# A change to a kernel

A Trainium2 kernel in raw Bass. Each change is traced through the code before it is run; then its result is given, and at the end why.

## The inputs

From the reference program:

~~~python
D_MODEL = 2048
BATCH = 1
SEQ = 256
DEPTH = 2
N_MIXERS = 2
PLE_DIM = 256
CONV_K = 31
FFN_CONV_K = 3
D_FF = 5632
DIFF_HEAD_DIM = 128
DIFF_HEADS = D_MODEL // (2 * DIFF_HEAD_DIM)
Q_BLOCK = 128
N_CONV_LAYERS = (DEPTH + 1) // 2
N_ATTN_LAYERS = DEPTH // 2
RMS_EPS = 1e-6
LN_EPS = 1e-5
MASK_VALUE = -1e30
kernel_name = "hybrid_conformer_conv_diff_attn_convffn"
_drawn_inputs = setup_inputs
def setup_inputs(seed: int = 0) -> dict:
    key = jax.random.key(seed)
    ks = jax.random.split(key, 32)
    D, F, dh = D_MODEL, D_FF, DIFF_HEAD_DIM
    na, nb = N_CONV_LAYERS, N_ATTN_LAYERS
    nrm = lambda k, shape, s: jax.random.normal(k, shape, jnp.float32) * s
    gain = lambda k, shape: 1.0 + 0.05 * jax.random.normal(k, shape, jnp.float32)
    return {
        "x": nrm(ks[0], (BATCH, SEQ, D), 1.0),
        "p": nrm(ks[1], (DEPTH, BATCH, SEQ, PLE_DIM), 1.0),
        "pre_mix_g": gain(ks[2], (DEPTH, D)),
        "post_mix_g": gain(ks[3], (DEPTH, D)),
        "conv_w_pw1": nrm(ks[4], (na, D, 2 * D), D ** -0.5),
        "conv_b_pw1": nrm(ks[5], (na, 2 * D), 0.02),
        "conv_w_dw": nrm(ks[6], (na, CONV_K, D), CONV_K ** -0.5),
        "conv_b_dw": nrm(ks[7], (na, D), 0.02),
        "conv_ln_g": gain(ks[8], (na, D)),
        "conv_ln_b": nrm(ks[9], (na, D), 0.02),
        "conv_w_pw2": nrm(ks[10], (na, D, D), D ** -0.5),
        "conv_b_pw2": nrm(ks[11], (na, D), 0.02),
        "attn_w_qkv": nrm(ks[12], (nb, D, 3 * D), D ** -0.5),
        "attn_lambda_q1": nrm(ks[13], (nb, dh), 0.1),
        "attn_lambda_k1": nrm(ks[14], (nb, dh), 0.1),
        "attn_lambda_q2": nrm(ks[15], (nb, dh), 0.1),
        "attn_lambda_k2": nrm(ks[16], (nb, dh), 0.1),
        "attn_subln_g": gain(ks[17], (nb, 2 * dh)),
        "attn_w_o": nrm(ks[18], (nb, D, D), D ** -0.5),
        "pre_ffn_g": gain(ks[19], (DEPTH, D)),
        "post_ffn_g": gain(ks[20], (DEPTH, D)),
        "ffn_w_in": nrm(ks[21], (DEPTH, D, 2 * F), D ** -0.5),
        "ffn_w_dw": nrm(ks[22], (DEPTH, FFN_CONV_K, 2 * F), FFN_CONV_K ** -0.5),
        "ffn_w_out": nrm(ks[23], (DEPTH, F, D), F ** -0.5),
        "ple_pre_g": gain(ks[24], (DEPTH, D)),
        "ple_w_gate": nrm(ks[25], (DEPTH, D, D), D ** -0.5),
        "ple_b_gate": nrm(ks[26], (DEPTH, D), 0.02),
        "ple_w_proj": nrm(ks[27], (DEPTH, PLE_DIM, D), PLE_DIM ** -0.5),
        "ple_post_g": gain(ks[28], (DEPTH, D)),
    }
def setup_inputs(seed=0):
    import zlib
    import numpy as np
    out = dict(_drawn_inputs(seed))
    spreads = {}
    factors = {'attn_lambda_q1': 64.0,
     'attn_lambda_k1': 54.752,
     'attn_subln_g': 2.691,
     'ple_pre_g': 4.48,
     'ple_b_gate': 24.143,
     'attn_lambda_q2': 6.281,
     'attn_lambda_k2': 6.853}
    for name, (base, spread) in spreads.items():
        noise = np.random.default_rng([zlib.crc32(name.encode()), seed]).standard_normal(out[name].shape)
        drawn = base * np.exp(spread * noise) if base else spread * noise
        out[name] = __import__('jax').numpy.asarray(drawn.astype(out[name].dtype))
    for name, factor in factors.items():
        out[name] = (out[name] * factor).astype(out[name].dtype)
    return out
~~~

## The kernel

This version passes the check below. Parts that the changes do not touch are left out, as marked.

~~~python
import math
from contextlib import ExitStack
import concourse.bass as bass
from concourse import mybir
F32 = mybir.dt.float32
F32R = mybir.dt.float32r
ALU = mybir.AluOpType
ACT = mybir.ActivationFunctionType
AX_X = mybir.AxisListType.X
P = 128
RING = 4
UNIT_KT = 2
UNIT_N = 512
PAIR_N = UNIT_N // 2
# ... lines 15 to 19 left out
        self.sem, self.n, self.loop = sem, 0, None
# ... lines 21 to 25 left out
    def enter(self, i, per):
        self.loop = (i, per, self.n)
    def leave(self, count):
        _, per, start = self.loop
        assert self.n - start == per, (self.n - start, per)
        self.n, self.loop = start + per * count, None
def plus(i, per, k):
    return k if i is None else i * per + k
def trunk(nc, t, out):
    D = t["x"].shape[2]
    T = t["x"].shape[1]
    FF = t["ffn_w_out"].shape[1]
    DEPTH = t["p"].shape[0]
    PLE = t["p"].shape[3]
    CK = t["conv_w_dw"].shape[1]
    FK = t["ffn_w_dw"].shape[1]
    DH = t["attn_lambda_q1"].shape[1]
    HEADS = D // (2 * DH)
    KT = D // P
    FT = FF // P
    HALVES = T // P
    NC = D // UNIT_N
    UPC = KT // UNIT_KT
    FUPC = FT // UNIT_KT
    PIECES = NC * HALVES
    assert (DH, HALVES, FK, PLE, UPC, FUPC, DEPTH) == (P, 2, 3, 2 * P, 8, 22, 2)
    LAMBDA_INIT = 0.8 - 0.6 * math.exp(-0.3 * 1)
    SCALE = DH ** -0.5
# ... lines 54 to 60 stand in the diff
    SLOT_OF = (6, 10, 7, 11, 0, 4, 8, 1, 2, 3, 5, 9)
    EARLY = (2, 2)
    place, UNITS = {}, 0
# ... lines 64 to 67 left out
        place[name] = UNITS
# ... lines 69 to 75 left out
    sets_before = {"up0": 0, "qk": CH_FFN, "up1": CH_FFN + CH_QK}
    ADD = {"mix0": 0, "ffn0": 1, "ple0": 2, "mix1": 3, "ffn1": 4, "ple1": 5}
    LEFT = {"ln": 0, "ffn0": 1, "ple0": 2, "mix1": 3, "attn": 4, "ffn1": 5, "ple1": 6}
    HNORM = {"mix0": 0, "ffn0": 1, "ple0": 2, "mix1": 3, "ffn1": 4, "ple1": 5}
    ON_PE = (0, 2, 1)
    ON_DVE = (4, 6, 3, 5, 7)
    BLOCKS, PV_LAG = HEADS * HALVES, 6
    STEPS = BLOCKS + 2
    V_START = 2
    BPC = BLOCKS // NC
    V_POS = [V_START + a * (NC * UPC - 2 - V_START) // (STEPS - 1) for a in range(STEPS)]
    V_NEW = [b - a for a, b in zip([0] + V_POS, V_POS)]
    V_COPY = {next(a for a in range(STEPS) if V_POS[a] >= UPC * (c + 1)): c for c in range(NC - 1)}
    arena = -(-nc.sbuf_base // 32) * 32
# ... lines 90 to 103 left out
    ident = sb("ident", [P, P])
    ones = sb("ones", [P, P])
    p_rows = sb("p_rows", [P, HALVES, PLE])
    p_x = sb("p_x", [P, PLE // P, 2, T], F32R)
# ... lines 108 to 111 left out
    rstd = sb("rstd", [P, HALVES])
# ... lines 113 to 132 left out
    for layer in range(DEPTH):
# ... lines 134 to 144 left out
    def tenant(at, name, shape, dt=F32):
        assert at % 32 == 0
        return nc.alloc_sbuf_tensor_at(name, shape, dt, offset=at)
# ... lines 148 to 171 left out
    y_kept = tenant(x_at + nbytes([P, KT, T]), "y_kept", [P, PIECES, UNIT_N])
    x32 = tenant(x_at, "x32", [P, KT, T])
# ... lines 174 to 180 stand in the diff
    z_early = tenant(arena + 16 * SLOT, "z_early", [P, HALVES, EARLY[1] * UNIT_N])
    sig = tenant(arena + 9 * SLOT, "sig", [P, HALVES, UNIT_N])
    bias = tenant(arena + 14 * SLOT, "bias", [P, D])
    qk = tenant(arena, "qk", [P, HEADS, 4, T])
# ... lines 185 to 194 left out
    with ctx:
        def sem(name):
            return ctx.enter_context(nc.semaphore(name))
        ps = ctx.enter_context(nc.psum_tensor("ps", [P, 8, UNIT_N], F32))
        tiles = ps[:].rearrange("p b (k t) -> p (b k) t", t=T)
# ... lines 200 to 203 left out
        units_used = sem("units_used")
        set_free = sem("set_free")
        consts_landed = {name: sem(f"consts_landed_{name}") for name in ("first", "second", "pool")}
# ... lines 207 to 219 left out
        turned = sem("turned")
        x_hi = sem("x_hi")
        x_ready = sem("x_ready")
# ... lines 223 to 227 left out
        h_updated = sem("h_updated")
# ... lines 229 to 263 left out
        mid_ready = sem("mid_ready")
# ... lines 265 to 271 stand in the diff
        early_ready = sem("early_ready")
# ... lines 273 to 276 left out
        v_ready = sem("v_ready")
# ... lines 278 to 282 left out
        w_t_ready = sem("w_t_ready")
        pv_done = sem("pv_done")
        o_copied = sem("o_copied")
# ... lines 286 to 289 left out
        out_stored = sem("out_stored")
# ... lines 291 to 296 stand in the diff
            return sum(NC - EARLY[n] for n in range(layer)) + c - EARLY[layer]
        def used(u):
            return u + RING
# ... lines 300 to 342 left out
            def token_stage(name, w, units, chunks_per_loop=1):
                wv = w.rearrange("(k p) n -> p k n", p=P)
                with sp.Fori(0, w.shape[1] // (UNIT_N * chunks_per_loop)) as i:
                    for n in range(chunks_per_loop * units):
                        cc, j = divmod(n, units)
                        u = place[name] + n
                        columns = bass.ds(i * (chunks_per_loop * UNIT_N) + cc * UNIT_N, UNIT_N)
                        load(i, chunks_per_loop * units, u,
                             [(raw[:, u % RING, q], wv[:, UNIT_KT * j + q, columns]) for q in range(UNIT_KT)])
# ... lines 352 to 430 left out
        def _(pool):
# ... lines 432 to 460 left out
            pool.wait_ge(early_ready, EARLY[0])
            pool.dma_start(z_saved[0][:], z_early[:]).then_inc(early_stored, 16)
            power(rstd[:], meansq[:], HALVES)
            for layer in range(DEPTH):
                if layer == 1:
                    pool.wait_ge(early_ready, EARLY[0] + EARLY[1])
                    pool.dma_start(z_saved[1][:], z_early[:]).then_inc(early_stored, 16)
# ... lines 468 to 474 stand in the diff
                    nc.gpsimd.affine_select(out=mask[:, P:T], in_=mask[:, P:T], compare_op=ALU.is_ge, fill=MASK, base=0,
# ... lines 476 to 500 left out
        def _(act):
            act.sem_inc(stats_done, 1)
            act.sem_inc(hstats_done, 1)
            def split(i, per, first, n):
                for u in range(first, first + n):
                    act.wait_ge(landed[u % RING], plus(i, 32 * per // RING, 32 * (u // RING + 1)))
                    act.wait_ge(units_used, plus(i, per, slot_free(u)))
                    nc.scalar.copy(w_hi[:, u % RING], raw[:, u % RING]).then_inc(hi_split, 1)
            def chunk(i, per, first, post, tail=0, done=0):
                n = UPC - max(tail, 1)
                split(i, per, first + RING + done, n - done)
                post()
                split(i, per, first + RING + n, UPC - tail - n)
            def col(name, k=0):
                return cols[:, bass.ds(k + col_at[name], 1)]
            def h_squares(norm, add=None, pieces=range(PIECES)):
                for n in pieces:
                    c, half, columns = piece(n)
                    if add is None:
                        act.wait_ge(x_landed[c], 32)
                    else:
                        act.wait_ge(h_updated, PIECES * ADD[add] + n + 1)
                    act.wait_ge(hstats_done, PIECES * HNORM[norm] + n + 1)
                    nc.scalar.activation(h_sink[:], h[:, half, columns], ACT.Square,
# ... lines 525 to 532 stand in the diff
                    made(half)
# ... lines 534 to 551 stand in the diff
                split(None, 0, first + 4, 1)
                x_high(left, scale, range(8, KT))
# ... lines 554 to 558 left out
            def keep_rstd(n, bank=6):
                act.wait_ge(spread, n)
                nc.scalar.copy(rstd_all[:], ps[:, bank, 0:T]).then_inc(rstd_all_ready, 1)
            def keep_columns(some):
                for g in some:
# ... lines 564 to 566 left out
                    bank, at = column_bank(g)
# ... lines 568 to 647 left out
            def token_stage(name, add, biases=False, done=0):
                def post(i, c):
                    end = place[name] + UPC * (c + 1 if i is None else 1 + peeled)
                    def made(half):
                        if biases:
                            act.wait_ge(biased, c * HALVES + (half + 1))
                        else:
                            wait_chunk(act, name, c, half, plus(i, UPC, used(end)))
                    y_squares(c * HALVES + PIECES * ADD[add], lambda half: ps[:, c * HALVES + half], c, made)
                peeled = int(done > 0)
                if done:
# ... lines 659 to 676 stand in the diff
# ... lines 677 to 681 left out
                        act.wait_ge(units_used, plus(i, per, used(first + UPC)))
                        nc.scalar.copy(qk[:, c], ps[:, 4 * s:4 * s + 4, T:2 * T]).then_inc(low_copied, 1)
# ... lines 684 to 720 left out
                    head_gain = lambda kt: lam[:, 6 + kt % 2:7 + kt % 2]
                    for a in range(STEPS):
# ... lines 723 to 727 left out
                        if a < BLOCKS:
                            exponentials(a)
# ... lines 730 to 745 stand in the diff
# ... lines 746 to 749 left out
                def up_chunk(i, c, s):
                    per, first = 2 * UPC, place[f"up{layer}"] + UPC * s
                    def ahead(k):
                        split(i, per, first + UPC + RING + k, 1)
                    split(i, per, first + 2 * RING, RING)
                    act.wait_ge(units_used, plus(i, per, used(first + UPC)))
# ... lines 756 to 759 left out
                    for f in range(4):
                        ins = nc.scalar.activation(acc[:, f], ext[:, f, 0:T], ACT.Copy,
                                                   scale=col(f"ffn_tap{layer}0", c * 2 + (f if f < 2 else FT + f - 2)))
# ... lines 763 to 802 left out
                    def post():
                        sigmoid(c)
                        squares(c)
# ... lines 806 to 813 left out
                if last:
# ... lines 815 to 818 left out
                    for k, n in enumerate(ON_PE):
                        _, half, columns = piece(n)
# ... lines 821 to 823 left out
                        act.dma_start(out[0].rearrange("(h p) n -> p h n", p=P)[:, half, columns],
                                      h[:, half, columns]).then_inc(out_stored, 16)
        @block.vector
        def _(dve):
            dve.sem_inc(split_done, RING)
            dve.sem_inc(set_free, 2)
# ... lines 830 to 832 left out
            def split(i, per, first, n):
                for u in range(first, first + n):
                    dve.wait_ge(hi_split, plus(i, per, u + 1))
# ... lines 836 to 846 stand in the diff
# ... lines 847 to 849 left out
# ... lines 850 to 856 stand in the diff
            def times_gain(k, c, piece_of, last=False, kept=None, moved=y_moved):
                for half in range(HALVES):
                    dve.wait_ge(stats_done, k + (half + 2))
                    if last and half == HALVES - 1:
                        inverse_root(stat, D)
                    part = piece_of(half)
                    if kept is None:
                        step.mark(nc.vector.tensor_tensor(part, part, gain[:, bass.ds(c * UNIT_N, UNIT_N)], ALU.mult))
                    else:
                        nc.vector.tensor_tensor(kept(half), part, gain[:, bass.ds(c * UNIT_N, UNIT_N)], ALU.mult).then_inc(moved, 1)
            def residual(source, pieces):
                for n in pieces:
# ... lines 869 to 886 stand in the diff
                dve.wait_ge(rstd_ready, stats[0])
                residual(source, range(PIECES // 2))
                x_low(left, scale, range(0, 4))
                split(None, 0, first + 1, 1)
# ... lines 891 to 901 stand in the diff
                dve.wait_ge(rstd_ready, stats[0])
            def diagonals(source):
                for half in range(HALVES):
                    nc.vector.tensor_scalar(diag[:, half], ident[:], source(half), None, ALU.mult).then_inc(diag_ready, 1)
# ... lines 906 to 908 left out
            def add_bias(c, made, product, dst, scale=None):
                for half in range(HALVES):
                    made(half)
                    rows = bias[:, bass.ds(c * UNIT_N, UNIT_N)]
                    if scale is None:
                        ins = nc.vector.tensor_tensor(dst(half), product(half), rows, ALU.add)
# ... lines 915 to 922 stand in the diff
                if kt % 2 == 0:
                    dve.wait_ge(x_turned, kt // 2 + 1)
                nc.vector.tensor_scalar(x32[:, kt], tiles[:, KT // 2 + kt % (KT // 2)], col("pre_mix_g", kt), None,
                                        ALU.mult).then_inc(x32_ready, 1)
            dve.wait_ge(hstats_done, PIECES * (HNORM["mix0"] + 1) + 1)
# ... lines 928 to 1061 left out
            split(None, 0, RING + 1, 1)
# ... lines 1063 to 1069 stand in the diff
                def post(i, c):
                    bank = lambda half: ps[:, c * HALVES + half]
# ... lines 1072 to 1094 stand in the diff
                        split(i, per, first + 2 * RING, RING)
                        if i is None and c == 0:
                            dve.wait_ge(rstd_all_ready, 3)
                        dve.wait_ge(low_copied, c + (sets_before["qk"] + 1))
# ... lines 1099 to 1102 left out
                        nc.vector.tensor_tensor(qk[:, c], qk[:, c], rstd_tiles, ALU.mult).then_inc(set_free, 1)
# ... lines 1104 to 1155 left out
                    def head_norm(c):
                        dve.wait_ge(rstd_ready, stats[0])
                        dve.wait_ge(o_copied, BPC * (c + 1))
                        for half in range(HALVES):
                            part = hn[:, half, UNIT_N * c:UNIT_N * (c + 1)].rearrange("p (a e) -> p a e", e=2 * DH)
                            nc.vector.tensor_tensor(part, part, orstd[:, 2 * c:2 * c + 2, half].unsqueeze(2).to_broadcast([P, 2, 2 * DH]),
                                                    ALU.mult).then_inc(hn_ready, 1)
                    head_gain = lambda kt: lam[:, 6 + kt % 2:7 + kt % 2]
                    dve.wait_ge(early_stored, 32)
                    for a in range(STEPS):
# ... lines 1166 to 1172 left out
                        c, k = divmod(a - PV_LAG - 1, BPC)
                        if c >= 1 and k == 0:
# ... lines 1175 to 1187 stand in the diff
                    x_low("attn", head_gain, range(8, 12))
# ... lines 1189 to 1196 stand in the diff
                    dve.wait_ge(p_hi, layer + 1)
                    nc.vector.tensor_tensor(p_x[:, :, 1], tiles[:, 14:16], p_x[:, :, 0].bitcast(F32),
# ... lines 1199 to 1202 left out
                def up_chunk(i, c, s):
                    per, first = 2 * UPC, place[f"up{layer}"] + UPC * s
                    number = c + (layer * CH_FFN + 1)
                    def ahead(k):
                        split(i, per, first + UPC + RING + k, 1)
# ... lines 1208 to 1320 left out
        def _(pe):
            pe.sem_inc(units_used, RING)
            mm = nc.tensor.matmul
            def turn(n_before, chunks):
                for c in chunks:
                    pe.wait_ge(hn_ready, n_before + HALVES * (c + 1))
                    for half in range(HALVES):
# ... lines 1328 to 1335 stand in the diff
                        kt += 4 * c
                        if n == 0:
                            pe.wait_ge(h_updated, PIECES * ADD[add] + HALVES * c + 1)
                        if n == 2:
# ... lines 1340 to 1357 stand in the diff
                            ins = mm(ps[:, 4 * s + f, 0:T], w_lo[:, u % RING, q, columns], x[:, kt, 0],
# ... lines 1359 to 1374 stand in the diff
                feature_chunk(None, 0, name, 0, 0, left, 0, between)
# ... lines 1376 to 1379 left out
            def half_unit(u, bank, kts, operand, start, stop, half):
                for q, kt in enumerate(kts):
                    hi, lo = (operand[:, kt, a, P * half:P * (half + 1)] for a in range(2))
                    first, last = start and q == 0, stop and q == UNIT_KT - 1
# ... lines 1384 to 1390 left out
            def token_unit(u, bank, kts, operand, start, stop, between=lambda: None):
                half_unit(u, bank, kts, operand, start, stop, 0)
                between()
                half_unit(u, bank, kts, operand, start, stop, 1)
            def token_chunk(i, first, bank, left=None, between=lambda j: None, start_with=4):
                for j in range(UPC):
                    u = first + j
                    if left is not None:
                        pe.wait_ge(x_ready, KT * LEFT[left] + max(2 * j + 2, start_with))
                    pe.wait_ge(split_done, plus(i, UPC, is_split(u)))
                    token_unit(u, bank, (2 * j, 2 * j + 1), x, j == 0, j == UPC - 1)
                    between(j)
            def token_stage(name, left, start_with=4):
                with pe.Fori(0, NC) as i:
                    token_chunk(i, place[name], lambda half: ps[:, i * HALVES + half], left, start_with=start_with)
# ... lines 1406 to 1433 left out
            def keep_warm(n, bank):
                for _ in range(n):
                    mm(ps[:, bank, 0:P], ident[:], ident[:], start=True, stop=True)
# ... lines 1437 to 1517 left out
            def project_early(c, half):
                for k in range(PLE // P):
                    ins = mm(ps[:, 5 - 2 * c + half], p_32[:, k, P * half:P * (half + 1)], w_early[:, c, k],
                             start=k == 0, stop=k == PLE // P - 1)
                return ins
            pe.wait_ge(early_loaded, 16 * EARLY[0])
# ... lines 1524 to 1527 left out
            project_early(1, 1).then_inc(early_made, 1)
            token_chunk(None, place["pw2"], lambda half: ps[:, half], "ln", start_with=2)
            pe.wait_ge(early_ready, EARLY[0])
            with pe.Fori(0, NC - 1) as i:
                token_chunk(i, place["pw2"] + UPC, lambda half: ps[:, (i + 1) * HALVES + half])
            for layer in range(DEPTH):
                if layer == 1:
# ... lines 1535 to 1547 stand in the diff
                            pe.wait_ge(rstd_all_ready, 3)
                    feature_stage("qk", "mix1", CH_QK, between_qk)
                    def v_units(units):
                        for n in units:
                            c, j = divmod(n, UPC)
                            if j == 0 and c >= 2:
                                pe.wait_ge(v_ready, c - 1)
# ... lines 1555 to 1557 left out
                    def weighted_sum(b, bank):
                        head = b // 2
                        for k in range(b % 2 + 1):
                            ins = mm(ps[:, bank, 0:2 * DH], w_t[:, head, b % 2 + k], v_sb[:, k, 2 * DH * head:2 * DH * (head + 1)],
                                     start=k == 0, stop=k == b % 2)
                        ins.then_inc(pv_done, 1)
                    pe.wait_ge(set_free, sets_before["qk"] + CH_QK + 1)
                    for a in range(STEPS):
# ... lines 1566 to 1576 left out
                        if a >= 2:
                            d = a - 2
                            pe.wait_ge(wts_ready, d + 1)
                            if d:
                                pe.wait_ge(w_t_ready, d)
# ... lines 1582 to 1584 left out
                        if a >= PV_LAG:
                            d = a - PV_LAG
                            pe.wait_ge(v_ready, d // BPC + 1)
                            pe.wait_ge(w_t_ready, d + 1)
# ... lines 1589 to 1603 stand in the diff
                        if j == 3:
                            turn(0, range(3, 4))
# ... lines 1606 to 1614 stand in the diff
                        for half in range(HALVES):
                            ins = nc.tensor.transpose(tiles[:, 14 + k, P * half:P * (half + 1)],
# ... lines 1617 to 1627 stand in the diff
                        pe.wait_ge(rstd_all_ready, (2, 4)[layer])
                feature_stage(f"up{layer}", f"ffn{layer}", CH_FFN, embedding_rows)
# ... lines 1630 to 1637 left out
                def project(c, between=lambda: None):
                    u = place[f"proj{layer}"] + c - EARLY[layer]
                    pe.wait_ge(split_done, is_split(u))
                    pe.wait_ge(y_moved, PIECES * layer + 2 * (c % 2) + 2)
                    token_unit(u, lambda half: ps[:, 2 * (c % 2) + half], (0, 1), p_x, True, True, between)
                project(2)
# ... lines 1644 to 1657 stand in the diff
                with pe.Fori(0, NC - 1 - last) as i:
                    token_chunk(i, place[f"gates{layer}"], lambda half: ps[:, (i + 1) * HALVES + half])
            first = place[f"gates{DEPTH - 1}"] + UPC * (NC - 2)
            bank = lambda half: ps[:, (NC - 1) * HALVES + half]
# ... lines 1662 to 1664 left out
            for half in range(HALVES):
                for j in range(UPC - RING, UPC):
                    pe.wait_ge(split_done, is_split(first + j))
                    half_unit(first + j, bank, (2 * j, 2 * j + 1), x, False, j == UPC - 1, half)
# ... lines 1669 to 1676 stand in the diff
        "conv_ln_b", "conv_w_pw2", "conv_b_pw2", "attn_w_qkv", "attn_lambda_q1", "attn_lambda_k1",
# ... lines 1678 to 1693 left out
~~~

## The check

Each version is built for the chip and then run in the instruction-level simulator with its race detector on. The run must end, and the outputs must be finite and agree with the reference within bounds. A version can fail by a data race, a semaphore race, a deadlock, NaN or inf, wrong values, a read of memory that it has not written, or a refusal by the build. The simulator fills memory that was never written with NaN and refuses most reads of bytes that still belong to an earlier tile.

## Change 1, to the kernel above

~~~diff
--- before.py
+++ after.py
@@ -54,7 +54,9 @@
     CH_GLU, CH_FFN, CH_QK = D // PAIR_N, FF // PAIR_N, D // PAIR_N
     ACT_PAIRS = 5
     PE_TAPS = 14
-    WARM_UP, WARM, MIX_WARM, END_WARM = 6, 5, (17, 13), 10
+    WARM_UP, MIX_WARM = 6, (15, 13)
+    QUICK = {"mix0": 0, "ple0": 1, "mix1": 2}
+    ALONE = ("ffn0", "mix1", "ffn1")
     GRING = 12
     PAIRS = 2 * CH_GLU
     SUMMED = PAIRS - 2
@@ -174,7 +176,7 @@
     xn = tenant(x_at + nbytes([P, KT, T]), "xn", [P, KT, T])
     tap_diag = tenant(x_at, "tap_diag", [P, PE_TAPS, P])
     wg = tenant(raw_at, "wg", [P, GRING, UNIT_KT, UNIT_N])
-    y_first = tenant(arena, "y_first", [P, HALVES, UNIT_N])
+    y_mix = tenant(arena, "y_mix", [P, PIECES, UNIT_N])
     z = tenant(arena, "z", [P, HALVES, D])
     p_32 = tenant(arena + 5 * SLOT - nbytes([P, PLE // P, T]), "p_32", [P, PLE // P, T])
     w_early = tenant(x_at + 4 * nbytes([P, 2, T]), "w_early", [P, EARLY[0], UNIT_KT, UNIT_N])
@@ -265,7 +267,8 @@
         biased = sem("biased")
         proj_ready = sem("proj_ready")
         y_moved = sem("y_moved")
-        first_moved = sem("first_moved")
+        mix_moved = sem("mix_moved")
+        h_begun = sem("h_begun")
         early_loaded = sem("early_loaded")
         p_copied = sem("p_copied")
         early_made = sem("early_made")
@@ -291,6 +294,8 @@
         sums_made = sem("sums_made")
         sums_kept = sem("sums_kept")
         def turned_at(left, kt):
+            if left in ALONE:
+                return 8 + 2 * (kt % 4) if kt < 12 else kt - 4
             homes = {"ple0": (12, 8, 12, 4), "ple1": (12, 8, 12, 4)}.get(left)
             return kt if homes is None else homes[kt // 4] + kt % 4
         def projected(layer, c):
@@ -468,7 +473,7 @@
                     power(rstd[:], meansq[:], HALVES)
                     for k, n in enumerate(("q1", "k1", "q2", "k2")):
                         pool.dma_start(lam_rows[:, k], t[f"attn_lambda_{n}"][0].partition_broadcast(P)).then_inc(lam_landed, 16)
-                    pool.wait_ge(h_updated, PIECES * (ADD["ple0"] + 1))
+                    pool.wait_ge(set_free, sets_before["qk"] + 2 + 3)
                     load_gain(t["post_mix_g"][1])
                     nc.gpsimd.memset(mask[:], 0.0).then_inc(pool_consts, 1)
                     pool.wait_ge(pool_consts, 7)
@@ -525,8 +530,8 @@
                                          accum_out=hstat[:, half, c:c + 1]).then_inc(hstats_done, 1)
             def x_high(left, scale, kts=range(KT)):
                 for kt in kts:
-                    if kt % 4 == 0:
-                        act.wait_ge(turned, PIECES * (LEFT[left] - 1) + kt // 2 + 2)
+                    if kt % 2 == 0:
+                        act.wait_ge(turned, PIECES * (LEFT[left] - 1) + kt // 2 + 1)
                     nc.scalar.activation(x[:, kt, 0], tiles[:, turned_at(left, kt)], ACT.Copy, scale=scale(kt)).then_inc(x_hi, 1)
             def y_squares(k, source, c, made, halves=range(HALVES)):
                 for half in halves:
@@ -534,18 +539,30 @@
                     act.wait_ge(stats_done, k + (half + 1))
                     nc.scalar.activation(y_sink[:], source(half), ACT.Square,
                                          accum_out=stat[:, half, bass.ds(c, 1)]).then_inc(stats_done, 1)
-            def new_h(add, left, scale, first):
-                x_high(left, scale, range(KT // 2))
-                h_squares(left, add, range(PIECES // 2))
-                x_high(left, scale, range(KT // 2, KT))
-                split(None, 0, first + RING, 2)
-                h_squares(left, add, range(PIECES // 2, PIECES))
-                split(None, 0, first + RING + 2, 2)
+            def new_h_quick(add, left, scale, first, cast):
+                def ahead(k):
+                    if k >= cast:
+                        split(None, 0, first + k, 1)
+                x_high(left, scale, range(0, 4))
+                ahead(2)
+                h_squares(left, add, range(0, 3))
+                x_high(left, scale, range(4, 8))
+                ahead(3)
+                h_squares(left, add, range(3, 4))
+                ahead(4)
+                h_squares(left, add, range(4, 6))
+                x_high(left, scale, range(8, 12))
+                ahead(5)
+                h_squares(left, add, range(6, 7))
+                x_high(left, scale, range(12, KT))
+                ahead(6)
+                h_squares(left, add, range(7, PIECES))
+                ahead(7)
             def new_h_behind(add, left, scale, first, project):
                 project(0)
                 split(None, 0, first + 2, 1)
+                x_high(left, scale, range(0, 4))
                 project(1)
-                x_high(left, scale, range(0, 4))
                 split(None, 0, first + 3, 1)
                 x_high(left, scale, range(4, 8))
                 h_squares(left, add, range(0, 4))
@@ -659,18 +676,21 @@
                     chunk(None, 0, place[name], lambda: post(None, 0), done=done)
                 with act.Fori(0, NC - peeled) as i:
                     chunk(i, UPC, place[name] + UPC * peeled, lambda: post(i, i + 1 if peeled else i))
+            split(None, 0, place["pw2"] + RING + 2, 2)
             act.wait_ge(early_made, 1)
             for c in range(EARLY[0]):
                 b = 5 - 2 * c
                 nc.scalar.copy(z_early[:, :, UNIT_N * c:UNIT_N * (c + 1)], ps[:, b:b + 2]).then_inc(early_ready, 1)
-            token_stage("pw2", "mix0", biases=True, done=2)
+            token_stage("pw2", "mix0", biases=True, done=4)
             for layer in range(DEPTH):
                 if layer == 1:
                     def project_early(c):
                         act.wait_ge(units_used, used(place["early1"] + c + 1))
                         nc.scalar.copy(z_early[:, :, UNIT_N * c:UNIT_N * (c + 1)],
-                                       ps[:, 4 + 2 * c:6 + 2 * c]).then_inc(early_ready, 1)
-                    new_h_behind("ple0", "mix1", lambda kt: col("pre_mix_g", KT + kt), place["qk"], project_early)
+                                       ps[:, 2 * c:2 * c + 2]).then_inc(early_ready, 1)
+                    for c in range(EARLY[1]):
+                        project_early(c)
+                    new_h_quick("ple0", "mix1", lambda kt: col("pre_mix_g", KT + kt), place["qk"], 2)
                     def qk_chunk(i, c, s, last):
                         per, first = 2 * UPC, place["qk"] + UPC * (c if i is None else 2 + s)
                         if i is None and c == 0:
@@ -730,16 +750,17 @@
                         if a > PV_LAG:
                             o_squares(a - PV_LAG - 1)
                     o_squares(BLOCKS - BPC - 1)
-                    split(None, 0, place["v"] + RING + V_POS[-1], NC * UPC - V_POS[-1])
+                    x_high("attn", head_gain, range(0, 4))
+                    split(None, 0, place["v"] + RING + V_POS[-1], 1)
                     copy_v(NC - 1)
-                    x_high("attn", head_gain, range(0, 4))
+                    split(None, 0, place["v"] + RING + V_POS[-1] + 1, 1)
                     for b in range(BLOCKS - BPC, BLOCKS):
                         o_squares(b)
                     x_high("attn", head_gain, range(4, 12))
                     split(None, 0, place["wo"] + RING, 2)
                     x_high("attn", head_gain, range(12, KT))
                     token_stage("wo", "mix1", done=2)
-                new_h(f"mix{layer}", f"ffn{layer}", lambda kt: col("pre_ffn_g", layer * KT + kt), place[f"up{layer}"])
+                new_h_quick(f"mix{layer}", f"ffn{layer}", lambda kt: col("pre_ffn_g", layer * KT + kt), place[f"up{layer}"], RING)
                 def p_high(layer):
                     act.wait_ge(p_turned, layer + 1)
                     nc.scalar.copy(p_x[:, :, 0], tiles[:, 14:16]).then_inc(p_hi, 1)
@@ -836,11 +857,11 @@
                     dve.wait_ge(units_used, plus(i, per, slot_free(u)))
                     nc.vector.tensor_tensor(w_lo[:, u % RING], raw[:, u % RING], w_hi[:, u % RING].bitcast(F32),
                                             ALU.subtract).then_inc(split_done, 1)
-            def chunk(i, first, post, last=False, done=0):
-                split(i, UPC, first + RING + done, UPC - 1 - done)
+            def chunk(i, first, post, last=False, done=0, behind=1):
+                split(i, UPC, first + RING + done, UPC - behind - done)
                 post()
                 if not last:
-                    split(i, UPC, first + RING + UPC - 1, 1)
+                    split(i, UPC, first + RING + UPC - behind, behind)
             def col(name, k=0):
                 return cols[:, bass.ds(k + col_at[name], 1)]
             def inverse_root(partial, count):
@@ -850,7 +871,9 @@
                 nc.vector.tensor_scalar(meansq[:], ssum[:], 1.0 / count, RMS_EPS, ALU.mult, ALU.add).then_inc(var_ready, 1)
             def x_low(left, scale, kts=range(KT)):
                 for kt in kts:
-                    if kt % 2 == 0:
+                    if left in ALONE and kt < 12:
+                        dve.wait_ge(x_hi, KT * LEFT[left] + kt + 1)
+                    elif kt % 2 == 0:
                         dve.wait_ge(x_hi, KT * LEFT[left] + kt + 2)
                     nc.vector.scalar_tensor_tensor(x[:, kt, 1], tiles[:, turned_at(left, kt)], scale(kt), x[:, kt, 0].bitcast(F32),
                                                    ALU.mult, ALU.subtract).then_inc(x_ready, 1)
@@ -869,18 +892,37 @@
                     c, half, columns = piece(n)
                     nc.vector.scalar_tensor_tensor(h[:, half, columns], source(c, half), rstd[:, half:half + 1],
                                                    h[:, half, columns], ALU.mult, ALU.add).then_inc(h_updated, 1)
-            def new_h(source, left, scale, first):
+            def residual_begun(source):
+                for q in range(UNIT_N // PAIR_N):
+                    columns = slice(PAIR_N * q, PAIR_N * (q + 1))
+                    for half in range(HALVES):
+                        nc.vector.scalar_tensor_tensor(h[:, half, columns], source(0, half)[:, columns], rstd[:, half:half + 1],
+                                                       h[:, half, columns], ALU.mult, ALU.add).then_inc(h_updated if q else h_begun, 1)
+            def new_h_quick(source, left, scale, first, done):
+                def ahead(k):
+                    if k >= done:
+                        split(None, 0, first + k, 1)
                 dve.wait_ge(dve_step, step.value())
                 dve.wait_ge(rstd_ready, stats[0])
-                residual(source, range(PIECES // 2))
-                x_low(left, scale, range(KT // 2))
-                split(None, 0, first + RING - 1, 1)
-                residual(source, range(PIECES // 2, PIECES))
-                x_low(left, scale, range(KT // 2, KT))
-                split(None, 0, first + RING, 2)
+                residual_begun(source)
+                x_low(left, scale, range(0, 2))
+                residual(source, range(2, 3))
+                x_low(left, scale, range(2, 4))
+                ahead(1)
+                residual(source, range(3, 4))
+                ahead(2)
+                x_low(left, scale, range(4, 8))
+                ahead(3)
+                residual(source, range(4, 6))
+                ahead(4)
+                residual(source, range(6, PIECES))
+                x_low(left, scale, range(8, 12))
+                ahead(5)
+                x_low(left, scale, range(12, KT))
+                ahead(6)
                 dve.wait_ge(hstats_done, PIECES * (HNORM[left] + 1) + 1)
                 inverse_root(hstat, D)
-                split(None, 0, first + RING + 2, 2)
+                ahead(7)
                 dve.wait_ge(rstd_ready, stats[0])
             def new_h_behind(source, left, scale, first):
                 dve.wait_ge(dve_step, step.value())
@@ -891,11 +933,11 @@
                 x_low(left, scale, range(4, 8))
                 split(None, 0, first + 2, 1)
                 residual(source, range(PIECES // 2, PIECES))
-                split(None, 0, first + 3, 1)
+                split(None, 0, first + 3, 2)
                 x_low(left, scale, range(8, 12))
-                split(None, 0, first + 4, 1)
+                split(None, 0, first + 5, 1)
                 x_low(left, scale, range(12, KT))
-                split(None, 0, first + 5, 2)
+                split(None, 0, first + 6, 1)
                 dve.wait_ge(hstats_done, PIECES * (HNORM[left] + 1) + 1)
                 inverse_root(hstat, D)
                 split(None, 0, first + 7, 1)
@@ -915,8 +957,8 @@
                     else:
                         ins = nc.vector.scalar_tensor_tensor(dst(half), product(half), scale(half), rows, ALU.mult, ALU.add)
                     ins.then_inc(biased, 1)
-            def first_kept(c, half):
-                return ps[:, 2 * c + half] if c else y_first[:, half]
+            def mix_kept(c, half):
+                return y_mix[:, c * HALVES + half]
             nc.vector.memset(u_ext[:, :, 0:PAD], 0.0).then_inc(pads_clear, 1)
             dve.wait_ge(cols_ready, 1)
             for kt in range(KT):
@@ -1063,7 +1105,7 @@
             low_of(7)
             dve.wait_ge(p_hi, 1)
             nc.vector.tensor_tensor(p_x[:, :, 1], p_32[:], p_x[:, :, 0].bitcast(F32), ALU.subtract).then_inc(p_ready, 1)
-            def token_stage(name, add, biases=False, done=0):
+            def token_stage(name, add, biases=False, done=0, behind=1):
                 dve.wait_ge(gain_landed, 16 * (ADD[add] + 1))
                 if biases:
                     dve.wait_ge(bias_landed, 16)
@@ -1072,23 +1114,19 @@
                     if biases:
                         end = place[name] + UPC * (1 + int(done > 0) if i is not None else c + 1)
                         add_bias(c, lambda half: wait_chunk(dve, name, c, half, plus(i, UPC, used(end))), bank, bank)
-                    if i is None and c == 0:
-                        times_gain(PIECES * ADD[add], 0, bank, kept=lambda half: y_first[:, half], moved=first_moved)
-                    else:
-                        times_gain(c * HALVES + PIECES * ADD[add], c, bank, i is None and c == NC - 1)
+                    times_gain(c * HALVES + PIECES * ADD[add], c, bank, i is None and c == NC - 1,
+                               lambda half: y_mix[:, bass.ds(c * HALVES + half, 1)].rearrange("p a n -> p (a n)"), mix_moved)
                 if done:
                     chunk(None, place[name], lambda: post(None, 0), done=done)
                 peeled = int(done > 0)
                 with dve.Fori(0, NC - 1 - peeled) as i:
-                    step.enter(i, HALVES)
                     chunk(i, place[name] + UPC * peeled, lambda: post(i, i + 1 if peeled else i))
-                    step.leave(NC - 1 - peeled)
-                chunk(None, place[name] + UPC * (NC - 1), lambda: post(None, NC - 1), True)
-            token_stage("pw2", "mix0", biases=True, done=2)
+                chunk(None, place[name] + UPC * (NC - 1), lambda: post(None, NC - 1), True, behind=behind)
+            token_stage("pw2", "mix0", biases=True, done=2, behind=2)
             z_pieces = lambda c, half: z[:, half, UNIT_N * c:UNIT_N * (c + 1)]
             for layer in range(DEPTH):
                 if layer == 1:
-                    new_h_behind(z_pieces, "mix1", lambda kt: col("pre_mix_g", KT + kt), place["qk"])
+                    new_h_quick(z_pieces, "mix1", lambda kt: col("pre_mix_g", KT + kt), place["qk"], 1)
                     rstd_diagonals()
                     def qk_chunk(i, c, s, last):
                         per, first = 2 * UPC, place["qk"] + UPC * (c if i is None else 2 + s)
@@ -1175,13 +1213,15 @@
                             head_means(c - 1)
                         if c >= 1 and k == 1:
                             head_norm(c - 1)
+                    assert NC * UPC - V_POS[-1] == 2
                     copy_o(BLOCKS - BPC - 1)
+                    x_low("attn", head_gain, range(0, 4))
                     head_means(NC - 2)
-                    split(None, 0, place["v"] + RING + V_POS[-1], NC * UPC - V_POS[-1])
+                    split(None, 0, place["v"] + RING + V_POS[-1], 1)
                     head_norm(NC - 2)
                     for b in range(BLOCKS - BPC, BLOCKS):
                         copy_o(b)
-                    x_low("attn", head_gain, range(0, 4))
+                    split(None, 0, place["v"] + RING + V_POS[-1] + 1, 1)
                     head_means(NC - 1)
                     x_low("attn", head_gain, range(4, 8))
                     head_norm(NC - 1)
@@ -1189,8 +1229,8 @@
                     split(None, 0, place["wo"] + RING, 2)
                     x_low("attn", head_gain, range(12, KT))
                     token_stage("wo", "mix1", done=2)
-                dve.wait_ge(first_moved, HALVES * (layer + 1))
-                new_h(first_kept, f"ffn{layer}", lambda kt: col("pre_ffn_g", layer * KT + kt), place[f"up{layer}"])
+                dve.wait_ge(mix_moved, PIECES * (layer + 1))
+                new_h_quick(mix_kept, f"ffn{layer}", lambda kt: col("pre_ffn_g", layer * KT + kt), place[f"up{layer}"], 2 + layer)
                 rstd_diagonals()
                 nc.vector.memset(ext[:, :, 0:FK - 1], 0.0).then_inc(pads_clear, 1)
                 def p_low(layer):
@@ -1328,8 +1368,20 @@
                         for kt in range(4 * c, 4 * c + 4):
                             ins = nc.tensor.transpose(tiles[:, kt, P * half:P * (half + 1)], hn[:, half, P * kt:P * (kt + 1)], ident[:])
                     ins.then_inc(turned, HALVES)
+            BECOMES = {"mix0": "ffn0", "ffn0": "ple0", "ple0": "mix1", "mix1": "ffn1", "ffn1": "ple1"}
+            def turn_begun(add):
+                for q in range(UNIT_N // PAIR_N):
+                    for half in range(HALVES):
+                        if q:
+                            pe.wait_ge(h_updated, PIECES * ADD[add] + half + 1)
+                        else:
+                            pe.wait_ge(h_begun, HALVES * QUICK[add] + half + 1)
+                        for kt in (2 * q, 2 * q + 1):
+                            ins = nc.tensor.transpose(tiles[:, turned_at(BECOMES[add], kt), P * half:P * (half + 1)],
+                                                      h[:, half, P * kt:P * (kt + 1)], ident[:])
+                    ins.then_inc(turned, 1)
             def turn_h(add, chunks):
-                left = {"ffn0": "ple0", "ffn1": "ple1"}.get(add)
+                left = BECOMES[add]
                 for c in chunks:
                     for n in range(4 * HALVES):
                         half, kt = (0, n) if n < 4 else (1, n - 4)
@@ -1340,18 +1392,23 @@
                             pe.wait_ge(h_updated, PIECES * ADD[add] + HALVES * (c + 1))
                         ins = nc.tensor.transpose(tiles[:, turned_at(left, kt), P * half:P * (half + 1)], h[:, half, P * kt:P * (kt + 1)], ident[:])
                     ins.then_inc(turned, HALVES)
+            def turn_rest(add, j):
+                if j in (0, 2, 4):
+                    c = j // 2 + 1
+                    pe.wait_ge(x_ready, KT * LEFT[BECOMES[add]] + (4, 8, 10)[j // 2])
+                    turn_h(add, range(c, c + 1))
             def spread_statistic(bank, n):
                 pe.wait_ge(diag_ready, 2 * n)
                 for half in range(HALVES):
                     ins = mm(ps[:, bank, P * half:P * (half + 1)], ones[:], diag[:, half], start=True, stop=True)
                 ins.then_inc(spread, 1)
             def feature_chunk(i, per, name, s, c, left, n, between=None):
-                def product(j, blocks):
+                def product(j):
                     u = place[name] + n * UPC + j
                     pe.wait_ge(split_done, plus(i, per, is_split(u)))
                     for q in range(UNIT_KT):
                         kt = UNIT_KT * j + q
-                        for f in blocks:
+                        for f in range(4):
                             columns = slice(P * f, P * (f + 1))
                             mm(ps[:, 4 * s + f], w_hi[:, u % RING, q, columns], x[:, kt].rearrange("p a t -> p (a t)"),
                                start=kt == 0, stop=False)
@@ -1359,16 +1416,10 @@
                                      start=False, stop=kt == KT - 1)
                     return ins
                 pe.wait_ge(set_free, c + (sets_before[name] + 1))
-                early = 0
-                if i is None and n == 0:
-                    early = 2
-                    pe.wait_ge(x_ready, KT * LEFT[left] + 4)
-                    for j in range(early):
-                        product(j, (0, 1))
                 for j in range(UPC):
                     if i is None and n == 0:
-                        pe.wait_ge(x_ready, KT * LEFT[left] + max(2 * j + 2, KT // 2))
-                    product(j, (2, 3) if j < early else (0, 1, 2, 3)).then_inc(units_used, 1)
+                        pe.wait_ge(x_ready, KT * LEFT[left] + 2 * j + 2)
+                    product(j).then_inc(units_used, 1)
                     if between is not None:
                         between(j)
             def feature_stage(name, left, chunks, between):
@@ -1535,13 +1586,13 @@
                     for c in range(EARLY[1]):
                         u = place["early1"] + c
                         pe.wait_ge(split_done, is_split(u))
-                        pe.wait_ge(biased, 2 * PIECES - 2 * (EARLY[1] - 1 - c))
-                        token_unit(u, lambda half: ps[:, 4 + 2 * c + half], (0, 1), p_x, True, True)
-                    turn_h("ple0", range(NC // 2))
+                        pe.wait_ge(biased, PIECES + 2 * (c + 1))
+                        token_unit(u, lambda half: ps[:, 2 * c + half], (0, 1), p_x, True, True)
+                    pe.wait_ge(biased, 2 * PIECES)
+                    turn_begun("ple0")
+                    pe.wait_ge(early_ready, EARLY[0] + EARLY[1])
                     def between_qk(j):
-                        if j == 2:
-                            pe.wait_ge(early_ready, EARLY[0] + EARLY[1])
-                            turn_h("ple0", range(NC // 2, NC))
+                        turn_rest("ple0", j)
                         if j == 6:
                             spread_statistic(6, 4)
                         if j == UPC - 1:
@@ -1589,15 +1640,17 @@
                             if d:
                                 pe.wait_ge(o_copied, d)
                             weighted_sum(d, 7)
+                    pe.wait_ge(v_ready, NC - 1)
+                    turn(0, range(0, 1))
                     v_units(range(V_POS[-1], NC * UPC))
-                    turn(0, range(0, 1))
-                    pe.wait_ge(v_ready, NC)
-                    pe.wait_ge(w_t_ready, BLOCKS)
-                    pe.wait_ge(o_copied, BLOCKS - BPC)
-                    for b in range(BLOCKS - BPC, BLOCKS):
-                        weighted_sum(b, 7 - b % BPC)
-                    turn(0, range(1, 2))
                     def rest_of_o(j):
+                        if j == 0:
+                            pe.wait_ge(v_ready, NC)
+                            pe.wait_ge(w_t_ready, BLOCKS)
+                            pe.wait_ge(o_copied, BLOCKS - BPC)
+                            for b in range(BLOCKS - BPC, BLOCKS):
+                                weighted_sum(b, 7 - b % BPC)
+                            turn(0, range(1, 2))
                         if j == 1:
                             pe.wait_ge(o_copied, BLOCKS)
                             turn(0, range(2, 3))
@@ -1606,9 +1659,10 @@
                     token_chunk(None, place["wo"], lambda half: ps[:, half], "attn", rest_of_o)
                     with pe.Fori(0, NC - 1) as i:
                         token_chunk(i, place["wo"] + UPC, lambda half: ps[:, (i + 1) * HALVES + half])
-                pe.wait_ge(first_moved, HALVES * (layer + 1))
+                pe.wait_ge(mix_moved, PIECES * layer + HALVES)
                 keep_warm(MIX_WARM[layer], 0)
-                turn_h(f"mix{layer}", range(NC // 2))
+                pe.wait_ge(mix_moved, PIECES * (layer + 1))
+                turn_begun(f"mix{layer}")
                 def turn_p(layer):
                     pe.wait_ge(p_landed, 16 * (layer + 1))
                     for k in range(PLE // P):
@@ -1617,11 +1671,9 @@
                                                       p_rows[:, half, P * k:P * (k + 1)], ident[:])
                     ins.then_inc(p_turned, 1)
                 def embedding_rows(j):
-                    if j == 1:
-                        turn_h(f"mix{layer}", range(NC // 2, NC))
-                    if j == 4:
+                    turn_rest(f"mix{layer}", j)
+                    if j == 5:
                         turn_p(layer)
-                    if j == 5:
                         spread_statistic(6, (3, 5)[layer])
                     if j == UPC - 1:
                         pe.wait_ge(p_ready, 2 + 2 * layer)
@@ -1644,14 +1696,13 @@
                 project(3, lambda: turn_h(f"ffn{layer}", range(1)))
                 turn_h(f"ffn{layer}", range(1, NC // 2))
                 pe.wait_ge(proj_ready, projected(layer, 3))
-                keep_warm(WARM, 0)
                 def rest_of_h(j):
                     if j == 2:
                         pe.wait_ge(proj_ready, projected(layer, NC))
                         turn_h(f"ffn{layer}", range(NC // 2, NC))
                     if j == 5 and layer == 0:
                         turn_p(1)
-                token_chunk(None, place[f"gate{layer}"], lambda half: ps[:, half], f"ple{layer}", rest_of_h)
+                token_chunk(None, place[f"gate{layer}"], lambda half: ps[:, half], f"ple{layer}", rest_of_h, start_with=2)
                 if layer == 0:
                     pe.wait_ge(p_ready, 3)
                 last = int(layer + 1 == DEPTH)
@@ -1669,8 +1720,6 @@
             for k, n in enumerate(ON_PE):
                 _, half, columns = piece(n)
                 mm(ps[:, k], ident[:], h[:, half, columns], start=True, stop=False)
-                if half == 1:
-                    keep_warm(END_WARM, len(ON_PE))
                 pe.wait_ge(diag_ready, 11 + half)
                 mm(ps[:, k], diag[:, half], z[:, half, columns], start=False, stop=True).then_inc(sums_made, 1)
 _INS = ["x", "p", "pre_mix_g", "post_mix_g", "conv_w_pw1", "conv_b_pw1", "conv_w_dw", "conv_b_dw", "conv_ln_g",
~~~

### Trace

1. Hunks in order.
- Constants `MIX_WARM`, `QUICK`, `ALONE`; `WARM` and `END_WARM` go.
- `y_first` becomes `y_mix`, [P, 8, 512], at `arena`.
- Semaphores `mix_moved`, `h_begun`.
- `turned_at`: new tiles for ffn0, mix1, ffn1.
- Pool: the `post_mix_g[1]` load and the mask memset wait on `set_free`.
- ACT: `x_high` waits per pair; `new_h_quick`; `new_h_behind` reordered; pw2 `done=4`; early1 copied from banks 0-3; attention tail reordered.
- DVE: `behind`, `x_low` waits, `residual_begun`, `new_h_quick`, `times_gain` into `y_mix`, `step.enter/leave` removed, attention tail reordered.
- PE: `turn_begun`, `turn_rest`; `feature_chunk` loses its early products; early1 banks; last `weighted_sum` group moves inside wo chunk 0; `turn_p` at j=5; `start_with=2`; two `keep_warm` calls removed.

2. Geometry. KT=16, NC=4, PIECES=8, UPC=8; tile n lies in bank n//2. For ALONE, kt 0-3, 4-7 and 8-11 use tiles 8, 10, 12, 14 (first halves of banks 4-7), and kt 12-15 use tiles 8, 9, 10, 11 (banks 4, 5). Chunk 0 of `feature_stage` has s=0 and writes banks 0-3.

3. Do the counts hold? `turn_begun` adds 1+1 to `turned`, `turn_h` 2 per chunk: 8. `residual_begun` gives 2 `h_begun` and 2 `h_updated`; pieces 2-7 give 6 more: 8. For ffn0 the base is 8*(1-1)=0; `x_high` needs 1 at kt 0, 2 at kt 2, 3 at kt 4 (the counter jumps 2 to 4), 8 at kt 14. `h_begun` targets are 1,2 / 3,4 / 5,6 in the order mix0, ple0, mix1. ACT's `h_squares` of piece 0 waits `h_updated` base+1, raised by the q=1 half-0 write, which DVE issues after the q=0 write, so the wait covers both; the q=0 write is also covered through PE, since `x_high(0..3)` precedes it and waited `turned` 1, which followed `h_begun`. Counts agree.

4. Bank reuse in ffn0. PE writes kt 0,1 in banks 4,5, then kt 2,3 in banks 6,7 while ACT reads 4,5. DVE reads kt only after `x_hi >= KT*LEFT + kt + 1`, when ACT has moved to another bank. `turn_rest` j=0 waits `x_ready` base+4 before kt 4-7; j=2 waits base+8 before kt 8-11; j=4 waits base+10, so kt 8,9 have left banks 4,5 before kt 12-15 arrive. For kt 12-15 DVE waits per pair, a bank at a time. Disjoint throughout.

5. j=5: `turn_p` writes tiles 14:16 (bank 7) and `spread_statistic(6, ...)` writes tile 12. Those held kt 11 and kt 10. Product j=5 waited `x_ready >= base + 2*5+2 = 12`, which covers both. In qk the spread comes at j=6, after base+14.

6. Deadlock in the quick path, ffn0. PE j=0 needs `x_ready` +2, then +4; DVE runs `x_low(0..3)` with only `residual(2)` between. `turn_h` c=1 needs `h_updated` 3 and 4; 4 follows `ahead(1)`, skipped for done=2. ACT `ahead(4)` needs unit first+0 consumed, done at j=0. DVE `ahead(4)` precedes `residual(6,7)`, and ACT issues `ahead(4)` after `h_squares(3)`, which needs only 4. ACT `x_high(8..11)` needs c=2, which needs `x_ready` +8 and `h_updated` 6, both earlier on DVE than `x_low(8..11)`. ACT `ahead(5)` and `ahead(6)` need j=1 and j=2 consumed. No cycle forms.

7. Split sequences. ACT pw2: +4,+5 from the old code, +6,+7 new, then `done=4` gives n=7, split(first+8, 3), post, split(first+11, 1): contiguous. DVE's last pw2 chunk with behind=2 splits first+4..first+9, that is up0+0,+1, and done=2 resumes at +2. For wo, behind=1 reaches up1+2 and done=3 resumes at +3. The new ACT split of pw2+6,+7 needs pw2+2,+3 consumed by PE's chunk 0, and stands ahead of the early copies.

8. Do those later early copies race? They read `ps[:, b:b+2]` with b=5,3, so banks 3-6. PE's chunk 0 writes banks 0,1, and `pe.wait_ge(early_ready, EARLY[0])` precedes banks 2-7. `z_early` sits at arena+16*SLOT; SLOT is not printed, and `y_mix` is 8*512*4 = 16384 bytes from `arena`, the same span as `z` [P,2,2048].

9. Who else lives in arena+0..16 KiB? `y_mix` grows from 4 KiB to 16 KiB. `p_32` ends at arena+5*SLOT and is read by `project_early` and DVE's `p_x` subtraction before pw2's posts. The homes of `hn`, `w_t`, `v_sb`, `ext`, `acc` and the conv buffers are in lines left out. `mix_kept` is read after `mix_moved >= PIECES*(layer+1)`, all eight pieces written under that name.

10. PSUM handover after mixing. `keep_warm(…, 0)` waits `mix_moved` +2, so banks 0,1 have been read by `times_gain`, which itself waited ACT's `stats_done`. `turn_begun` waits +8, freeing banks 4-7 and 0-3. `times_gain` reads one PSUM and one SBUF input, which is legal.

11. early1. PE writes banks 0,1 after `biased >= 8+2` and banks 2,3 after 8+4; pw2 gave 8, so ple0's chunks 0 and 1 have been read. `biased >= 16` frees banks 4-7 for `turn_begun("ple0")`. `early_ready >= 4` precedes qk chunk 0 into banks 0-3. ACT runs both `project_early` first; each waits only on PE units that precede `turn_begun`. Whether ACT cast qk+0,+1 earlier (`cast=2`) is in lines left out.

12. Attention tail, PE. New order: `v_ready >= 3`, `turn(0, range(0,1))` into tiles 0-3 (banks 0,1), `v_units(30..31)`, then wo chunk 0 writing banks 0,1. V_POS[-1] = 2 + 17*28//17 = 30, so the assert holds. wo j=0 waits `x_ready` base+4, so tiles 0-3 are read. The banks of v are in lines left out; the wait on `c-1` for c>=2 shows two alternating pairs, and `v_ready >= 3` frees chunk 2's pair, which chunk 0 shared. After j=0, `v_ready >= 4` precedes `weighted_sum` into banks 7-4 and the turn into banks 2,3.

13. Tail cycle? DVE `x_low(0..3)` needs ACT `x_high(0..3)`, which needs the turn, which needs `hn_ready` 2 from `head_norm(0)` inside the step loop. wo j=0 needs unit wo+0 split: V index 32 = 28+RING, split inside the loop since V_POS[-1]+RING = 34 = wo+2. ACT's split of wo+2 needs v+30 consumed; `copy_v(3)` follows; wo+3 needs v+31. DVE's `copy_o(12..15)` needs `pv_done`, produced after j=0, and precedes the wo+3 split, needed at j=3 only. wo j=1 has no `x_ready` need past base+4; j=2 needs base+6, from `x_low(4..7)` after `head_means(3)`, whose ACT `o_squares` precede `x_high(4..11)`. The j=1 turn needs `head_norm(2)`, issued before `copy_o`. It resolves.

14. Pool wait. `set_free >= 22+2+3 = 27` (CH_FFN=22, 2 initial) is met at qk's third chunk, after DVE's `new_h_quick`; this is later than `h_updated >= 24`. The preceding `power` serves the mix1 norm, so qk does not depend on the blocked Pool queue; the `lam_rows` loads are issued ahead of it.

15. ple path with `start_with=2`. Homes are tiles 12-15 (banks 6,7) for kt 0-3, 8-11 for kt 4-7; the gate chunk writes banks 0,1 after `proj_ready >= projected(layer,3)`, kept. DVE reads kt 0,1 in bank 6 while ACT reads bank 7. ACT's `x_high(0..3)` before `project(1)` needs the turn made between the halves of PE's `project(3)`, which does not wait on ACT's `project(1)`. Removed `keep_warm` calls carried no waits.

16. Weighing. No printed line shows an unordered access, an unmet wait or an illegal operand. The riskiest new accesses are `turn_h` chunk 3 into banks 4,5, closed by the `(4, 8, 10)` wait on `x_ready`, and the wider `y_mix`, whose neighbours are not printed; a data race there is the residual risk. The version is expected to pass.

Verdict before the run: it passes the check (chance of passing: 62 in 100).

### Result

The version passed the check. It also gave the right result on a Trainium2 chip.

## Why change 1 passed

A near version failed with a data race:

~~~text
PsumBankConflict: PSUM bank conflict (core 0): DVE READ(ps) and the earlier Activation READ(ps) both use PSUM bank 6, partitions 0-31, and nothing orders them: the earlier instruction is Activation instruction #289 and engine DVE is only synchronized with Activation instructions through #288.
Prior Instruction I-3184 : ACT Activation out=[dt.float32r@x_50_set+512:[[8192, 128], [1, 256]]] in=[dt.float32@ps_set+3328:[[4096, 128], [1, 256]], 0, dt.float32@cols_72_set+115:[[706, 128], [1, 1]], 0] func=ActivationFunctionType.Copy  update:S[x_hi]++1
[cut]
~~~

From that version to this one (the hunks that bear on the fault; 3 others are left out):

~~~diff
--- before.py
+++ after.py
@@ -57,4 +57,5 @@
     WARM_UP, MIX_WARM = 6, (15, 13)
     QUICK = {"mix0": 0, "ple0": 1, "mix1": 2}
+    ALONE = ("ffn0", "mix1", "ffn1")
     GRING = 12
     PAIRS = 2 * CH_GLU
@@ -294,6 +295,8 @@
         sums_kept = sem("sums_kept")
         def turned_at(left, kt):
-            homes = {"attn": (0, 4, 8, 12), "ple0": (12, 8, 12, 4), "ple1": (12, 8, 12, 4)}.get(left, (12, 8, 12, 8))
-            return homes[kt // 4] + kt % 4
+            if left in ALONE:
+                return 8 + 2 * (kt % 4) if kt < 12 else kt - 4
+            homes = {"ple0": (12, 8, 12, 4), "ple1": (12, 8, 12, 4)}.get(left)
+            return kt if homes is None else homes[kt // 4] + kt % 4
         def projected(layer, c):
             return sum(NC - EARLY[n] for n in range(layer)) + c - EARLY[layer]
@@ -869,5 +872,8 @@
             def x_low(left, scale, kts=range(KT)):
                 for kt in kts:
-                    dve.wait_ge(x_hi, KT * LEFT[left] + kt + 1)
+                    if left in ALONE and kt < 12:
+                        dve.wait_ge(x_hi, KT * LEFT[left] + kt + 1)
+                    elif kt % 2 == 0:
+                        dve.wait_ge(x_hi, KT * LEFT[left] + kt + 2)
                     nc.vector.scalar_tensor_tensor(x[:, kt, 1], tiles[:, turned_at(left, kt)], scale(kt), x[:, kt, 0].bitcast(F32),
                                                    ALU.mult, ALU.subtract).then_inc(x_ready, 1)
@@ -1388,4 +1393,9 @@
                         ins = nc.tensor.transpose(tiles[:, turned_at(left, kt), P * half:P * (half + 1)], h[:, half, P * kt:P * (kt + 1)], ident[:])
                     ins.then_inc(turned, HALVES)
+            def turn_rest(add, j):
+                if j in (0, 2, 4):
+                    c = j // 2 + 1
+                    pe.wait_ge(x_ready, KT * LEFT[BECOMES[add]] + (4, 8, 10)[j // 2])
+                    turn_h(add, range(c, c + 1))
             def spread_statistic(bank, n):
                 pe.wait_ge(diag_ready, 2 * n)
~~~

The weak place is the pair of readers of `tiles`: ACT in `x_high` and DVE in `x_low`. Two tiles share one PSUM bank. The Trainium skill, "PSUM — Partial Sum Buffer", states that two engines on one bank and quadrant collide, read against read and on disjoint columns too. The message applies the same rule.

The near version put kt 0 and kt 1 in tiles 12 and 13, both in bank 6, and released DVE at `kt + 1`. The message fits. `ps_set+3328` is 6·512+256, tile 13, and `x_50_set+512` is kt 1. DVE was synchronized only through the ACT instruction before, so its read was likely kt 0 in tile 12. The stage is likely ffn0.

In this version, `8 + 2 * (kt % 4) if kt < 12` gives consecutive kt the tiles 8, 10, 12, 14 in banks 4 to 7. After `kt + 1`, ACT's next read is therefore in another bank. Where two kt still share a bank (kt 12 to 15, attn, ple0, ple1), `elif kt % 2 == 0` waits for `kt + 2`, so ACT has finished both. The `ALONE` homes reuse banks 4 to 7. The `x_ready` waits `(4, 8, 10)` in `turn_rest` hold PE, and through `turned` also ACT, until DVE has left.

The trace in hindsight. Steps 2 and 4 decided it: tiles 8, 10, 12, 14 under the `kt + 1` wait, pair waits for kt 12 to 15, and the `(4, 8, 10)` waits. Step 15 covered the pair wait for ple. Step 16 ranked `turn_h` chunk 3 and the wider `y_mix` riskiest, while the near run failed at the ACT and DVE reads of one bank.

Steps 6, 7 and 13 rested on the unprinted `slot_free` and `place` order. Step 12 guessed the banks of v, and step 14 guessed what `power` serves. The result settles the open doubts of steps 9 and 11, on the neighbours of `y_mix` and on `cast=2`.

To carry over. When a change moves PSUM tiles or shortens the wait between an ACT reader and a DVE reader, map each index to its bank and check which bank the leading engine reads next once the wait is met. Unordered reads by two engines of different columns in one bank and quadrant still conflict.
